# A change to a kernel

A Trainium2 kernel in raw Bass. Each change is traced through the code before it is run; then its result is given, and at the end why.

## The inputs

From the reference program:

~~~python
D_MODEL = 1024
BATCH = 1
SEQ = 512
DEPTH = 2
N_A_LAYERS = (DEPTH + 1) // 2
N_B_LAYERS = DEPTH - N_A_LAYERS
GDN_HEADS = 8
GDN_HEAD_DIM = 128
GDN_WIDTH = GDN_HEADS * GDN_HEAD_DIM
GDN_CONV = 4
GDN_CHUNK = 64
NSA_HEADS = 16
NSA_GROUPS = 4
NSA_HPG = NSA_HEADS // NSA_GROUPS
NSA_HEAD_DIM = 64
NSA_WIDTH = NSA_HEADS * NSA_HEAD_DIM
CMP_BLOCK = 32
CMP_STRIDE = 16
CMP_HIDDEN = 2 * NSA_HEAD_DIM
SEL_BLOCK = 64
TOP_N = 16
WINDOW = 512
Q_BLOCK = 128
N_BRANCHES = 3
N_KV_PARTS = 2 * N_BRANCHES
REL_BUCKETS = 32
REL_MAX_DIST = 128
MOE_GROUPS = 4
MOE_EXPERTS_PER_GROUP = 4
MOE_EXPERTS = MOE_GROUPS * MOE_EXPERTS_PER_GROUP
MOE_TOP_K = 2
MOE_HIDDEN = 256
DEEPNORM_ALPHA = (2 * DEPTH) ** 0.25
DEEPNORM_BETA = (8 * DEPTH) ** -0.25
LN_EPS = 1e-5
NORM_EPS = 1e-6
NEG_INF = -1e30
CHUNK = 64
EPS = 1e-6
NEG_INF_2 = -1e30
N_BRANCH = 3
BR_WIDTH = 512
SGU_BLOCK = 128
SGU_GROUPS = 8
SGU_GROUP_DIM = BR_WIDTH // SGU_GROUPS
MLA_HEADS = 8
MLA_NOPE = 64
MLA_ROPE = 32
MLA_V = 64
def setup_inputs(seed=0):
    out = dict(first_inputs(seed))
    for name, value in second_inputs(seed + 1).items():
        if name != "x":
            out[name + "_2"] = value
    return out
def setup_inputs(seed=0):
    import zlib
    import numpy as np
    out = dict(_drawn_inputs(seed))
    spreads = {}
    factors = {'gdn_norm_w': 6.586,
     'cmp_k_pos': 8.0,
     'cmp_v_pos': 2.831,
     'moe_b_grp': 3.454,
     'moe_b_rt': 6.01,
     'sgu_ln_b_2': 4.929,
     'mla_q_norm_g_2': 4.828,
     'mla_kv_norm_g_2': 3.101}
    for name, (base, spread) in spreads.items():
        noise = np.random.default_rng([zlib.crc32(name.encode()), seed]).standard_normal(out[name].shape)
        drawn = base * np.exp(spread * noise) if base else spread * noise
        out[name] = jnp.asarray(drawn.astype(out[name].dtype))
    for name, factor in factors.items():
        out[name] = (out[name] * factor).astype(out[name].dtype)
    return out
~~~

## The kernel

This version passes the check below. Parts that the changes do not touch are left out, as marked.

~~~python
import math
from contextlib import ExitStack
import concourse.bass as bass
import numpy as np
from concourse import mybir
F32 = mybir.dt.float32
F32R = mybir.dt.float32r
I32 = mybir.dt.int32
U32 = mybir.dt.uint32
ALU = mybir.AluOpType
ACT = mybir.ActivationFunctionType
AX = mybir.AxisListType
P = 128
T = 512
TT = T // P
D = 1024
KT = D // P
HALF = KT // 2
NEG = -1e30
GDN_H = 8
GDN_EPS = 1e-6
LN_EPS = 1e-5
ALPHA = 4 ** 0.25
LEVELS = 7
NSA_H = 16
NSA_G = 4
DH = 64
N_CMP = (T - 32) // 16 + 1
N_EXP = 16
HID = 256
class Stage:
    def __init__(self, nc, name):
        self.nc, self.name, self.sems, self.ctx = nc, name, [], ExitStack()
    def sem(self, name):
        s = self.nc.alloc_semaphore(f"{self.name}_{name}")
        self.sems.append(s)
        return s
    def sb(self, name, shape, dt=F32):
        return self.ctx.enter_context(self.nc.sbuf_tensor(f"{self.name}_{name}", shape, dt))
    def ps(self, name, banks):
        return self.ctx.enter_context(self.nc.psum_tensor(f"{self.name}_{name}", [P, banks, 512], F32))
    def __enter__(self):
        return self
    def __exit__(self, *e):
        if e[0] is None:
            self.nc.clear_and_free_semaphores(self.sems)
            self.nc.all_engine_barrier()
        self.ctx.close()
        return False
class Link:
    def __init__(self, eng, sem):
        self.eng, self.sem, self.n = eng, sem, 0
# ... lines 53 to 64 left out
class WeightSlots:
    def __init__(self, st):
        self.f = [st.sb(f"wf{u}", [P, HALF, 512]) for u in range(2)]
        self.h = [st.sb(f"wh{u}", [P, HALF, 512], F32R) for u in range(2)]
        self.l = [st.sb(f"wl{u}", [P, HALF, 512], F32R) for u in range(2)]
        self.loaded = [st.sem(f"w_loaded{u}") for u in range(2)]
        self.hi_ready = st.sem("w_hi_ready")
        self.lo_ready = st.sem("w_lo_ready")
        self.blocks, self.loads = 0, 0
class WeightRun:
    def __init__(self, slots, n, src, parts=1, cols=lambda b: 512):
        self.s, self.n, self.src, self.parts, self.cols = slots, n, src, parts, cols
# ... lines 77 to 80 left out
    def attach(self, st, banks=4):
# ... lines 82 to 90 left out
    def hi(self, act, b, u, before=None):
# ... lines 92 to 109 left out
    def load_first(self, sp):
        self.load(sp, 0)
    def hi_first(self, act, before=None):
        self.hi(act, 0, 0, before)
    def lo_first(self, pool):
        self.lo(pool, 0, (0,))
# ... lines 116 to 174 left out
def column_block(w, row0, col):
    def src(u):
        part = w[row0 + HALF * P * u:row0 + HALF * P * (u + 1), bass.ds(col, 512)]
        return [(0, part.rearrange("(k p) n -> p k n", p=P))]
    return src
def to_feature_major(g, st, src, pe_after, act_after=None):
# ... lines 181 to 230 left out
        ws = run.attach(st)
# ... lines 232 to 318 left out
        rows, spread = st.ps("rows", 1), st.ps("spread", 4)
# ... lines 320 to 361 left out
        bias, alog = st.sb("bias", [P, GDN_H]), st.sb("alog", [P, GDN_H])
# ... lines 363 to 367 left out
        p_cum, v_cum, done = st.sem("p_cum"), st.sem("v_cum"), st.sem("done")
# ... lines 369 to 419 left out
def stage_gdn_chunks(g, a, qkvz, gt, qk_t, k_dec):
    nc = g.nc
    with Stage(nc, "gchunk") as st:
# ... lines 423 to 435 left out
        with nc.Block() as block:
# ... lines 437 to 516 left out
            def _(act):
                def front(h, i, r):
# ... lines 519 to 522 left out
                    for c in range(TT):
                        col = GDN_H * c + h
                        act.activation(b["dec"][:, c, :], b["dec"][:, c, :], ACT.Exp,
                                       bias=gt["neg_gc"][:, col:col + 1]).then_inc(act_done[i], 1)
# ... lines 527 to 546 left out
            def _(dve):
                dve.wait_ge(ld, 16)
                def masked(t, lv):
# ... lines 550 to 567 left out
                    dve.tensor_tensor(flat(b["at"][:]), flat(b["decb"][:]), ps[i][:, 2, :],
                                      ALU.mult).then_inc(dve_done[i], 1)
# ... lines 570 to 622 left out
def stage_gdn_scan(g, a, qkvz, gt, qk_t, k_dec):
    nc = g.nc
    with Stage(nc, "gscan") as st:
        state = st.sb("state", [P, GDN_H, P])
        v_new = st.sb("v_new", [P, GDN_H, P])
        ps_p, ps_o, ps_s = st.ps("p", 2), st.ps("o", 2), st.ps("s", 2)
# ... lines 629 to 634 left out
        with nc.Block() as block:
# ... lines 636 to 666 left out
            def _(dve):
                for c in range(TT):
                    for half in range(2):
# ... lines 670 to 673 left out
                        dve.tensor_tensor(v_new[:, h0:h0 + 4, :],
                                          qkvz[:, 2 * GDN_H + h0:2 * GDN_H + h0 + 4, P * c:P * c + P],
                                          ps_p[:, half, :].rearrange("p (h n) -> p h n", h=4),
                                          ALU.subtract).then_inc(v_done, 1)
                    for half in range(2):
                        dve.wait_ge(s_done, 2 * c + half + 1)
                        dve.wait_ge(o_done, 2 * c + half + 1)
                        for h in range(4 * half, 4 * half + 4):
                            col = GDN_H * c + h
                            dve.scalar_tensor_tensor(state[:, h, :], state[:, h, :], gt["dlast"][:, col:col + 1],
                                                     bank(ps_s, h), ALU.mult, ALU.add).then_inc(s_out, 1)
# ... lines 685 to 693 left out
def stage_gdn_out(g, a, nxt, qkvz):
    nc = g.nc
    n = GDN_H
    with Stage(nc, "gout") as st:
# ... lines 698 to 700 left out
        rows, spread = st.ps("rows", 1), st.ps("spread", 4)
# ... lines 702 to 705 left out
        with nc.Block() as block:
# ... lines 707 to 712 left out
            def _(act):
# ... lines 714 to 719 left out
                act.activation(root[:], rows[0:n, 0, :], ACT.Sqrt, scale=1.0 / P,
                               bias=g.eps6[0:n, :]).then_inc(rooted, 1)
# ... lines 722 to 751 left out
            @block.gpsimd
            def _(pool):
                nxt.lo_first(pool)
                for r in range(n):
# ... lines 756 to 777 stand in the diff
                def body(b):
                    for t in range(TT):
                        dve.wait_ge(ws.acc_ready, b * 4 + (t + 1))
                        h = g.h[:, t, bass.ds(b * 512, 512)]
                        dve.scalar_tensor_tensor(h, h, alpha, ws.acc[:, t, :],
                                                 ALU.mult, ALU.add).then_inc(ws.evicted, 1)
                over(dve, 2, body)
def stage_norm(g, name, src, dst, gain, shift, eps, center, nxt=None):
    nc = g.nc
    with Stage(nc, name) as st:
# ... lines 788 to 793 left out
        scaled, gained, done = st.sem("scaled"), st.sem("gained"), st.sem("done")
        n_ld = 32 if shift else 16
        turn = to_feature_major(g, st, dst, lambda pe: pe.wait_ge(done, TT))
        with nc.Block() as block:
# ... lines 798 to 805 left out
            def _(dve):
                if center:
                    for t in range(TT):
                        for i in range(2):
                            dve.bn_stats(stats[:, t, i, :], src[:, t, 512 * i:512 * i + 512]).then_inc(stat, 1)
# ... lines 811 to 816 left out
                for t in range(TT):
                    if center:
                        dve.tensor_scalar(dst[:, t, :], src[:, t, :], mv[:, t, 0:1], inv[:, t:t + 1],
                                          ALU.subtract, ALU.mult).then_inc(scaled, 1)
                        dve.wait_ge(scaled, t + 1)
                        dve.tensor_tensor(dst[:, t, :], dst[:, t, :], gb[:], ALU.mult).then_inc(gained, 1)
                    else:
                        dve.scalar_tensor_tensor(dst[:, t, :], src[:, t, :], inv[:, t:t + 1], gb[:],
                                                 ALU.mult, ALU.mult).then_inc(done, 1)
                turn[2](dve)
            @block.scalar
            def _(act):
                if center:
                    act.wait_ge(agg, TT)
                    act.activation(root[:], mv[:, :, 1], ACT.Sqrt,
                                   bias=(g.eps5 if eps == LN_EPS else g.eps6)[:]).then_inc(rooted, 1)
                else:
# ... lines 834 to 837 left out
                    act.activation(root[:], mv[:, :, 1], ACT.Sqrt, scale=1.0 / D, bias=g.eps6[:]).then_inc(rooted, 1)
# ... lines 839 to 842 left out
            def _(pool):
                if center:
                    for t in range(TT):
                        pool.wait_ge(gained, t + 1)
                        pool.tensor_tensor(dst[:, t, :], dst[:, t, :], bb[:], ALU.add).then_inc(done, 1)
# ... lines 848 to 853 left out
def stage_route(g, name, a, layer, rt):
    nc = g.nc
    G, E = 4, 4
    with Stage(nc, name) as st:
# ... lines 858 to 870 left out
        blocks, incl, base = st.sb("blocks", [P, N_EXP]), st.sb("incl", [P, N_EXP]), st.sb("base", [P, N_EXP])
# ... lines 872 to 982 left out
def stage_experts(g, name, a, layer, rt):
    nc = g.nc
    wg, wu, wd = a["moe_w_gate"][layer], a["moe_w_up"][layer], a["moe_w_down"][layer]
    rows = g.moe_rows
    with Stage(nc, name) as st:
# ... lines 988 to 1022 left out
        with nc.Block() as block:
# ... lines 1024 to 1175 left out
            def _(dve):
# ... lines 1177 to 1193 left out
                def lo(j, b):
                    dve.wait_ge(w_hi[0], j * 2 + (b + 1))
                    dve.tensor_tensor(wl[0][:], wf[b][0][:], wh[0][:].bitcast(F32), ALU.subtract).then_inc(w_lo[0], 1)
# ... lines 1197 to 1202 left out
                def body(j, b, i, last_pair):
# ... lines 1204 to 1213 left out
                    dve.tensor_tensor(htl[:].rearrange("p k n -> p (k n)"), ps_t[:, 0, 0:HID],
                                      hth[:].rearrange("p k n -> p (k n)").bitcast(F32),
                                      ALU.subtract).then_inc(tl_out, 1)
# ... lines 1217 to 1227 left out
                for t in range(TT):
                    dve.tensor_scalar(g.h[:, t, :], g.h[:, t, :], ALPHA, None, ALU.mult).then_inc(scaled, 1)
# ... lines 1230 to 1235 left out
NSA_ROW = 2 * T
NSA_BIAS = 896
def stage_tables(g, a):
    nc = g.nc
    with Stage(nc, "tables") as st:
        tbl, onehot = st.sb("tbl", [32, NSA_H]), st.sb("onehot", [32, NSA_ROW])
        mask = st.sb("mask", [NSA_H, NSA_ROW])
        row = st.sb("row", [NSA_H, NSA_ROW])
        ca = st.sb("ca", [16, CA_ROW])
        ca_neg = st.sb("ca_neg", [16, CA_ROW])
        ps = st.ps("ps", 2)
        ld, mm, done, step, stored = (st.sem(x) for x in ("loaded", "mm", "done", "step", "stored"))
        with nc.Block() as block:
            @block.sync
            def _(sp):
                sp.dma_start(tbl[:], a["rel_bias"]).then_inc(ld, 16)
                sp.dma_start(onehot[:], a["c_t5_onehot"]).then_inc(ld, 16)
                sp.dma_start(mask[:], rows_of(a["c_t5_mask"], 0, NSA_ROW, NSA_H)).then_inc(ld, 16)
                sp.dma_start(ca[:, 0:2 * P + 1], a["ca_rel_bias_2"].rearrange("l h n -> (l h) n")).then_inc(ld, 16)
                sp.wait_ge(done, 2)
                sp.dma_start(g.nsa_rows, row[:]).then_inc(stored, 16)
                sp.dma_start(g.ca_rows, ca_neg[:]).then_inc(stored, 16)
                sp.wait_ge(stored, 32)
            @block.tensor
            def _(pe):
                pe.wait_ge(ld, 64)
                for j in range(2):
                    mm_ = pe.matmul(ps[0:NSA_H, j, :], tbl[:], onehot[:, 512 * j:512 * j + 512], start=True, stop=True)
                mm_.then_inc(mm, 1)
            @block.vector
            def _(dve):
                dve.wait_ge(mm, 1)
                dve.wait_ge(ld, 64)
                dve.scalar_tensor_tensor(row[:], ps[0:NSA_H].rearrange("p b n -> p (b n)"), -1.0, mask[:],
                                         ALU.mult, ALU.add).then_inc(done, 1)
                dve.tensor_copy(ca[:, 2 * P + 1:], ca[:, 2 * P:2 * P + 1].to_broadcast([16, CA_ROW - 2 * P - 1])).then_inc(step, 1)
                dve.wait_ge(step, 1)
                dve.tensor_scalar(ca_neg[:], ca[:], -1.0, None, ALU.mult).then_inc(done, 1)
def toeplitz(rows, head, width):
    n = rows.shape[1]
    return bass.AP(rows.tensor, rows.offset + head * n + n - (width + P - 1), [[1, P], [1, width]])
# ... lines 1277 to 1280 left out
def nsa_blocks(a):
    w_kv, w_in = a["nsa_w_kv"], a["nsa_w_in"][0]
    def columns(w, c0, c1):
        def src(u):
            rows = slice(HALF * P * u, HALF * P * (u + 1))
            return [(c, w[rows, x:x + 256].rearrange("(k p) n -> p k n", p=P)) for c, x in ((0, c0), (256, c1))]
# ... lines 1287 to 1293 stand in the diff
        ws = run.attach(st)
        narrow = NarrowProduct(g, st, 3 * NSA_H)
        pos_t, pos_loaded = st.sb("pos", [P, 2, 16]), st.sem("pos_loaded")
        e = st.sb("e", [P, TT, 48])
        c_loaded, g_exp, step, zeroed = st.sem("cmp_loaded"), st.sem("g_exp"), st.sem("step"), st.sem("zeroed")
        with nc.Block() as block:
            @block.sync
            def _(sp):
# ... lines 1302 to 1308 stand in the diff
                    for c in range(16):
                        sp.dma_start(n.w1[:, i, c], a[f"cmp_{x}_w1"][P * c:P * c + P, :]).then_inc(c_loaded, 16)
                for half in range(2):
                    sp.dma_start(n.w2k[:, half, :], a["cmp_k_w2"]).then_inc(c_loaded, 16)
# ... lines 1313 to 1315 left out
            def _(pe):
                narrow.multiply(pe)
                narrow.turn(pe)
                for b, (_, stationary) in enumerate(blocks):
                    ws.multiply(pe, b, g.xh, g.xl, stationary)
            @block.gpsimd
            def _(pool):
                pool.memset(n.raw[:, :, NSA_G, :], 0.0).then_inc(zeroed, 1)
                ws.lo(pool, 0, (1,))
                for b in range(1, len(blocks)):
                    ws.lo(pool, b)
# ... lines 1327 to 1333 stand in the diff
                    for u in range(2):
                        if (b, u) != (0, 0):
                            ws.hi(act, b, u)
                    if b == 0:
# ... lines 1338 to 1344 stand in the diff
                narrow.split(dve, 16)
                narrow.copy(dve)
                dve.wait_ge(g_exp, 1)
                link(dve.tensor_scalar(e[:], e[:], 1.0, None, ALU.add))
                link(dve.reciprocal(n.gate[:], e[:]))
                for b in range(len(blocks)):
                    for s in range(4):
# ... lines 1352 to 1358 left out
                        elif b == 1:
                            for grp in range(2):
                                for half in range(2):
                                    ins = dve.tensor_copy(n.kt[64 * half:64 * half + 64, s // 2, 2 * (s % 2) + grp, :],
# ... lines 1363 to 1368 left out
def stage_nsa_compress(g, a, n):
    nc = g.nc
    with Stage(nc, "ncomp") as st:
# ... lines 1372 to 1374 left out
        mm_hid, pb_done, hid_done, mm_out, done = (st.sem(x) for x in
            ("mm_hid", "pb_done", "hid_done", "mm_out", "done"))
        with nc.Block() as block:
# ... lines 1378 to 1393 left out
            def _(act):
                act.wait_ge(pb_done, 1)
                for i in range(2):
                    act.activation(hid[:, i].rearrange("p g n -> p (g n)"), ps[:, i, 0:NSA_G * N_CMP],
                                   ACT.Silu, bias=pb[:, i:i + 1]).then_inc(hid_done, 1)
            @block.vector
            def _(dve):
                dve.wait_ge(mm_hid, 1)
                dve.tensor_copy(pb[:], ps[:, 0:2, NSA_G * N_CMP]).then_inc(pb_done, 1)
                dve.wait_ge(mm_out, 1)
                dve.tensor_copy(n.kct[:].rearrange("p g n -> p (g n)"), ps[:, 2, 0:NSA_G * N_CMP]).then_inc(done, 1)
                dve.tensor_copy(n.vc[:].rearrange("p g n -> p (g n)"), ps[0:N_CMP, 3, 0:NSA_G * DH]).then_inc(done, 1)
def stage_nsa_cmp(g, a, n):
    nc = g.nc
    H4, W = 4, 16 * N_CMP
    with Stage(nc, "ncmp") as st:
        bias = [st.sb(f"bias{i}", [P, NSA_BIAS]) for i in range(4)]
# ... lines 1411 to 1415 left out
        ld, b_used, s_ready, v1, a1, p_done, t_done, out, step = (st.sem(x) for x in
            ("loaded", "b_used", "s_ready", "shifted", "exped", "p_done", "t_done", "out", "step"))
        with nc.Block() as block:
            @block.sync
            def _(sp):
                sp.dma_start(valid[:], a["c_cmp_valid"]).then_inc(ld, 16)
                for h in range(NSA_H):
                    if h >= 4:
                        sp.wait_ge(b_used, h - 3)
                    sp.dma_start(bias[h % 4][:], toeplitz(g.nsa_rows, h, NSA_BIAS)).then_inc(b_loaded[h % 4], 16)
            @block.tensor
            def _(pe):
                def scores(grp):
                    if grp >= 2:
                        pe.wait_ge(b_used, 4 * (grp - 1))
                    for hh in range(H4):
                        h = 4 * grp + hh
                        rows = slice(64 * (h % 2), 64 * (h % 2) + 64)
# ... lines 1434 to 1438 left out
                    mm.then_inc(s_ready, 1)
# ... lines 1440 to 1451 left out
            def _(dve):
                link = Link(dve, step)
                dve.wait_ge(ld, 16)
                for grp in range(NSA_G):
                    x, mm_, ll, rr = s[grp % 2], m[grp % 2], l[grp % 2], r[grp % 2]
                    dve.wait_ge(s_ready, grp + 1)
# ... lines 1458 to 1470 left out
                    for hh in range(H4):
                        ins = dve.tensor_tensor(x[:, hh], x[:, hh], mm_[:, hh].unsqueeze(2).to_broadcast([P, TT, N_CMP]),
                                                ALU.subtract)
# ... lines 1474 to 1477 left out
                    gate = n.gate[:, :, 12 * grp:12 * grp + 12].rearrange("p t (h b) -> p h t b", b=3)[:, :, :, 0]
                    link(dve.tensor_tensor(rr[:], rr[:], gate, ALU.mult))
# ... lines 1480 to 1487 left out
            def _(act):
                for grp in range(NSA_G):
                    act.wait_ge(v1, grp + 1)
                    act.activation(s[grp % 2][:], s[grp % 2][:], ACT.Exp, scale=-1.0).then_inc(a1, 1)
# ... lines 1492 to 1504 stand in the diff
        fin = finish(st)
        ps_s, ps_t, ps_o = [st.ps(f"pss{i}", nb) for i in range(2)], st.ps("pst", nb), \
            [st.ps(f"pso{i}", 1) for i in range(2)]
        m_loaded, masked = st.sem("m_loaded"), st.sem("masked")
        b_loaded = [st.sem(f"b_loaded{i}") for i in range(2)]
        s_ready, reduced, exped, normed, turned, copied, o_done, o_read, r_step = (st.sem(x) for x in
            ("s_ready", "reduced", "exped", "normed", "turned", "copied", "o_done", "o_read", "r_step"))
# ... lines 1512 to 1514 left out
        with nc.Block() as block:
            @block.sync
            def _(sp):
                if mask is not None:
                    sp.dma_start(mt[:], mask[:, 0:P]).then_inc(m_loaded, 16)
                for h in range(heads):
                    if h >= 2:
                        sp.wait_ge(reduced, TT * (h - 1))
# ... lines 1523 to 1534 stand in the diff
                    if n < U:
# ... lines 1536 to 1543 stand in the diff
                        h, i, width = unit(u)
                        pe.wait_ge(normed, u + 1)
                        if u >= 1:
                            pe.wait_ge(copied, u)
                        for b in range(nb):
                            for kt in range(i + 1):
                                mm = pe.transpose(ps_t[:, b, P * kt:P * kt + P], s[u % 3][:, b, P * kt:P * kt + P],
                                                  g.ident[:])
                        mm.then_inc(turned, 1)
                    if 0 <= n - 3:
                        u = n - 3
                        h, i, width = unit(u)
# ... lines 1556 to 1560 left out
                        parts = [(v(h, b, kt), ptb[u % 2][:, b, P * kt:P * kt + P])
                                 for b in range(nb) for kt in range(i + 1)] + extra(h, i)
                        for j, (lhs, rhs) in enumerate(parts):
# ... lines 1564 to 1566 left out
            def _(act):
                for n in range(U + 3):
                    if 0 <= n - 3 and (n - 3) % (2 * TT) == 2 * TT - 1:
                        fin.act(act, (n - 3) // (2 * TT), ps_o, o_done)
                    if 0 <= n - 2 < U:
# ... lines 1572 to 1575 left out
                        width = unit(u)[2]
                        act.activation(ptb[u % 2][:, :, 0:width], ps_t[:, :, 0:width], ACT.Copy).then_inc(copied, 1)
                    if n < U:
                        act.wait_ge(reduced, n + 1)
                        width = unit(n)[2]
                        for b in range(nb):
                            ins = act.activation(s[n % 3][:, b, 0:width], s[n % 3][:, b, 0:width], ACT.Exp, scale=-1.0,
                                                 bias=m[n % 3][:, b:b + 1], accum_out=l[n % 3][:, b:b + 1])
                        ins.then_inc(exped, 1)
            @block.vector
            def _(dve):
                for n in range(U + 3):
                    if n < U:
                        h, i, width = unit(n)
                        if mask is None:
                            dve.wait_ge(b_loaded[h % 2], 16 * (h // 2 + 1))
                        else:
                            dve.wait_ge(masked, h + 1)
                        dve.wait_ge(s_ready, n + 1)
# ... lines 1595 to 1601 left out
                    if 0 <= n - 1 < U:
                        u = n - 1
                        h, i, width = unit(u)
# ... lines 1605 to 1608 left out
                        if gate:
                            dve.tensor_tensor(r[u % 3][:], r[u % 3][:], gate(h, i), ALU.mult).then_inc(r_step, 1)
# ... lines 1611 to 1617 left out
class SplitOutput:
    def __init__(self, st, heads, hi, lo, factor=None):
        self.hi, self.lo, self.factor, self.heads = hi, lo, factor, heads
        self.hi_done, self.y_done = st.sem("hi_done"), st.sem("y_done")
        self.y = [st.sb(f"y{i}", [P, T]) for i in range(2)] if factor is not None else None
    def act(self, act, j, ps_o, o_done):
        if self.factor is None:
# ... lines 1625 to 1629 left out
    def dve(self, dve, j, ps_o, o_read):
        if self.factor is None:
            dve.wait_ge(self.hi_done, j + 1)
            dve.tensor_tensor(self.lo[:, j, :], ps_o[j % 2][:, 0, :], self.hi[:, j, :].bitcast(F32),
                              ALU.subtract).then_inc(o_read, 1)
        else:
            dve.wait_ge(self.o_done, 2 * TT * (j + 1))
            dve.tensor_tensor(self.y[j % 2][:], ps_o[j % 2][:, 0, :], self.factor[:, j, :],
                              ALU.mult).then_inc(self.y_done, 1)
            dve.wait_ge(self.hi_done, j + 1)
            dve.tensor_tensor(self.lo[:, j, :], self.y[j % 2][:], self.hi[:, j, :].bitcast(F32),
                              ALU.subtract).then_inc(o_read, 1)
# ... lines 1642 to 1650 stand in the diff
           gate=lambda h, i: n.gate[:, i, 3 * h + 1:3 * h + 3],
           extra=lambda h, i: [(n.vc[:, h // 4, :], n.pct[:, h, P * i:P * i + P])],
           finish=lambda st: SplitOutput(st, NSA_H, g.xh, g.xl))
BW = 512
BF = BW // P
MH = 8
MLA_NOPE, MLA_ROPE, MLA_QK = 64, 32, 96
MLA_SCALE = MLA_QK ** -0.5
COL = {"u": 0, "va": 512, "za": 1024, "mla": 1536, "zb": 1952, "qc": 2464, "kc": 2976, "vc": 3488,
       "zc": 4000, "g": 4512}
MLA_COLS = 256 + 128 + 32
PARTS = {"b": [("mla", False), ("zb", True)],
         "c": [("qc", True), ("kc", True), ("vc", False), ("zc", True)],
         "a": [("va", False), ("u", True), ("za", True)]}
def branch_run(slots, a, layer, part):
    w = a["w_in_2"][layer]
    def width(b):
        return MLA_COLS if PARTS[part][b][0] == "mla" else BW
    def source(b):
        c = COL[PARTS[part][b][0]]
        def src(u):
            rows = slice(HALF * P * u, HALF * P * (u + 1))
            return [(0, w[rows, c:c + width(b)].rearrange("(k p) n -> p k n", p=P))]
        return src
    return WeightRun(slots, len(PARTS[part]), source, cols=width)
# ... lines 1676 to 1679 left out
        ws = run.attach(st)
# ... lines 1681 to 1733 left out
def stage_spatial_gate(g, a, layer, s):
    nc = g.nc
    G = 8
    with Stage(nc, f"sgu{layer}") as st:
        wraw, wt = st.sb("wraw", [P, G, P]), st.sb("wt", [P, G, P])
        gain, shift = st.sb("gain", [P, BW]), st.sb("shift", [P, BW])
        bias = st.sb("bias", [P, BF, P])
# ... lines 1741 to 1822 left out
def load_latent(sp, a, layer, tiles, ld):
    uq, usw, kn, kv, gain, cq, sq_, kc, ks = tiles
# ... lines 1825 to 1828 left out
    sp.dma_start(ks[:], a["c_rope_sin"]).then_inc(ld, 16)
# ... lines 1830 to 1839 left out
def stage_latent(g, a, layer, s):
    nc = g.nc
    x = s.t["mla"]
    with Stage(nc, f"mla{layer}") as st:
        uq, usw, kn, kv, gain, cq, sq_, kc, ks = s.latent
# ... lines 1845 to 1849 left out
        ps_t, ps_q, ps_s, ps_k = st.ps("t", 2), st.ps("q", 2), st.ps("sw", 2), st.ps("k", 2)
# ... lines 1851 to 1855 left out
        with nc.Block() as block:
# ... lines 1857 to 1860 left out
            def _(act):
# ... lines 1862 to 1868 left out
                act.activation(root[:], ms[:], ACT.Sqrt, bias=g.eps6[:]).then_inc(rooted, 1)
                act.wait_ge(turned, 3)
                act.activation(xt[:, 2, :], ps_t[:, 0, :], ACT.Copy).then_inc(kv_taken, 1)
                for h in range(MH):
                    act.wait_ge(q_done, h + 1)
                    act.activation(s.mq[0:64, h, :], ps_q[0:64, h % 2, :], ACT.Copy, scale=-MLA_SCALE).then_inc(q_nope, 1)
# ... lines 1875 to 1912 left out
            def _(dve):
# ... lines 1914 to 1933 left out
                for h in range(MH):
                    ins = dve.tensor_copy(s.mk[64:96, h, :], ps_t[64:96, 1, :])
# ... lines 1936 to 1938 left out
                for h in range(MH):
                    if h < 4:
                        dve.wait_ge(k_done, h + 1)
                        dve.tensor_copy(s.mk[0:64, 2 * h, :], ps_k[0:64, h % 2, :])
                        dve.tensor_copy(s.mk[0:64, 2 * h + 1, :], ps_k[64:128, h % 2, :]).then_inc(k_out, 1)
# ... lines 1944 to 1946 left out
                    dve.wait_ge(q_nope, h + 1)
                    j = 32 * (h % 4)
                    dve.tensor_tensor(r1[64:96, :], ps_q[64:96, h % 2, :], cq[64:96, :], ALU.mult)
                    link(dve.tensor_tensor(r2[64:96, :], ps_s[j:j + 32, h // 4, :], sq_[j:j + 32, :], ALU.mult))
# ... lines 1951 to 1959 stand in the diff
           gate=None, extra=lambda h, i: [],
           finish=lambda st: SplitOutput(st, MH, s.yh[1], s.yl[1], s.t["zb"]))
# ... lines 1962 to 1970 stand in the diff
           gate=None, extra=lambda h, i: [], mask=a["c_block_bias"],
           finish=lambda st: SplitOutput(st, MH, s.yh[2], s.yl[2], s.t["zc"]))
def gate_run(slots, a, layer):
    return WeightRun(slots, 6, lambda r: column_block(a["w_in_2"][layer], 0, COL["g"] + 512 * r))
def stage_merge(g, a, layer, s, run, nxt):
    nc = g.nc
    wb = a["w_branch_2"][layer]
    with Stage(nc, f"merge{layer}") as st:
        ws = run.attach(st)
# ... lines 1980 to 1982 left out
        gate, prod = st.sb("gate", [P, 4, T]), st.sb("prod", [P, 2, T])
# ... lines 1984 to 1988 left out
        with nc.Block() as block:
# ... lines 1990 to 2017 left out
            def _(pool):
                ws.lo(pool, 0, (1,))
                for r in range(6):
# ... lines 2021 to 2023 left out
                    pool.tensor_tensor(wl[:], wf[:], wh[:].bitcast(F32), ALU.subtract).then_inc(lo_ready, 1)
                nxt.lo_first(pool)
            @block.scalar
            def _(act):
# ... lines 2028 to 2034 left out
                for r in range(6):
# ... lines 2036 to 2041 left out
                    for f in range(4):
# ... lines 2043 to 2045 left out
                        act.activation(gate[:, f, :], ws.acc[:, f, :], ACT.Sigmoid,
                                       bias=gb[:, n, 4 * j + f:4 * j + f + 1]).then_inc(ws.evicted, 1)
# ... lines 2048 to 2053 left out
            def _(dve):
                for r in range(6):
                    n, j = r // 2, r % 2
                    for f in range(4):
# ... lines 2058 to 2061 left out
                        if n == 0:
                            dve.tensor_tensor(out, gate[:, f, :], ps_b[:, f, :], ALU.mult).then_inc(b_out, 1)
                        else:
                            dve.tensor_tensor(prod[:, f % 2, :], gate[:, f, :], ps_b[:, f, :], ALU.mult).then_inc(b_out, 1)
                            dve.wait_ge(b_out, c)
                            dve.tensor_tensor(out, out, prod[:, f % 2, :], ALU.add).then_inc(added, 1)
                for k in range(KT):
                    dve.wait_ge(hi_done, k + 1)
                    dve.tensor_tensor(g.xl[:, k, :], merged[:, k, :], g.xh[:, k, :].bitcast(F32),
                                      ALU.subtract).then_inc(lo_done, 1)
def stage_branch_out(g, a, layer, run, nxt, store):
    nc = g.nc
    with Stage(nc, f"bout{layer}") as st:
        ws = run.attach(st)
# ... lines 2076 to 2080 left out
        with nc.Block() as block:
# ... lines 2082 to 2101 left out
            def _(act):
# ... lines 2103 to 2120 left out
                act.activation(root[:], ms[:, 0, :], ACT.Sqrt, scale=1.0 / D, bias=g.eps6[:]).then_inc(rooted, 1)
# ... lines 2122 to 2142 left out
def branch_layer(g, a, layer, runs, nxt, store):
    nc = g.nc
    with ExitStack() as part:
        def psb(name, shape, dt=F32, ctx=part):
            return ctx.enter_context(nc.sbuf_tensor(f"br{layer}_{name}", shape, dt))
# ... lines 2148 to 2157 left out
            s.mq, s.mk = psb("mq", [MLA_QK, MH, T], ctx=inner), psb("mk", [MLA_QK, MH, T], ctx=inner)
# ... lines 2159 to 2180 left out
def consts():
# ... lines 2182 to 2194 left out
        same = (i[:, None] // (2 * s)) == (i[None, :] // (2 * s))
# ... lines 2196 to 2214 left out
    half = MLA_ROPE // 2
    inv = np.float32(10000.0) ** (-np.arange(half, dtype=np.float32) / np.float32(half))
    ang = (np.arange(T, dtype=np.float32)[:, None] * inv[None, :]).astype(np.float32)
    cos, sin = np.cos(ang).astype(np.float32), np.sin(ang).astype(np.float32)
    c["c_rope_cos"] = np.ascontiguousarray(cos.reshape(TT, P, half).transpose(1, 0, 2))
    c["c_rope_sin"] = np.ascontiguousarray(sin.reshape(TT, P, half).transpose(1, 0, 2))
    scale = np.float32(-MLA_SCALE)
# ... lines 2222 to 2228 stand in the diff
        def psb(name, shape):
            return part.enter_context(nc.sbuf_tensor("nsa_" + name, shape, F32))
        n.qt, n.kt = psb("qt", [P, NSA_H // 2, T]), psb("kt", [P, 2, NSA_G, T])
# ... lines 2232 to 2247 stand in the diff
    with ExitStack() as part:
        rt = Globals()
        def psb(name, shape, dt=F32):
            return part.enter_context(nc.sbuf_tensor(f"rt{layer}_{name}", shape, dt))
# ... lines 2252 to 2256 left out
def ffn_norm(g, a, layer, nxt):
    stage_norm(g, f"ffn_ln{layer}", g.h, g.h, (a["ln_ffn_g"], layer * D), (a["ln_ffn_b"], layer * D), LN_EPS, True, nxt)
def program(nc, a, dump=None, stop=None):
    with ExitStack() as ctx:
        g = Globals()
        g.nc = nc
        def sb(name, shape, dt=F32):
            return ctx.enter_context(nc.sbuf_tensor(name, shape, dt))
# ... lines 2265 to 2268 left out
        g.moe_rows = nc.dram_tensor("moe_rows", (MAX_BLOCKS * P, D), F32, kind="Internal").ap()
# ... lines 2270 to 2294 left out
        with ExitStack() as part:
            def psb(name, shape, dt=F32):
                return part.enter_context(nc.sbuf_tensor(name, shape, dt))
# ... lines 2298 to 2302 left out
            with Stage(nc, "in_weights") as region:
                slots = WeightSlots(region)
                run = WeightRun(slots, 8, lambda b: column_block(a["gdn_w_in"][0], 0, b * 512))
                stage_load(g, a, run)
                stage_gdn_project(g, a, run, qkvz, ab)
# ... lines 2308 to 2311 left out
            with ExitStack() as inner:
                qk_t = inner.enter_context(nc.sbuf_tensor("qk_t", [P, GDN_H, T], F32))
                k_dec = inner.enter_context(nc.sbuf_tensor("k_dec", [P, GDN_H, T], F32))
# ... lines 2315 to 2318 left out
            with Stage(nc, "gdn_out_weights") as region:
                run = WeightRun(WeightSlots(region), 2, lambda b: column_block(a["gdn_w_o"][0], 0, b * 512))
                stage_gdn_out(g, a, run, qkvz)
                stage_out_proj(g, "gwo", run, ALPHA)
        stage_norm(g, "ln0", g.h, g.h, (a["ln_mix_g"], 0), (a["ln_mix_b"], 0), LN_EPS, True)
# ... lines 2324 to 2338 stand in the diff
        with Stage(nc, "branch_weights") as region:
            slots = WeightSlots(region)
            runs = [layer_runs(slots, a, layer) for layer in range(2)]
            ffn_norm(g, a, 1, runs[0]["b"])
            branch_layer(g, a, 0, runs[0], runs[1]["b"], None)
            branch_layer(g, a, 1, runs[1], None, a["out"][0])
IN_NAMES = [
    "x", "gdn_w_in", "gdn_conv_w", "gdn_a_log", "gdn_dt_bias", "gdn_norm_w", "gdn_w_o", "nsa_w_kv", "cmp_k_pos",
    "cmp_k_w1", "cmp_k_w2", "cmp_v_pos", "cmp_v_w1", "cmp_v_w2", "nsa_w_in", "nsa_w_o", "rel_bias", "ln_mix_g",
# ... lines 2348 to 2364 left out
~~~

## The check

Each version is built for the chip and then run in the instruction-level simulator with its race detector on. The run must end, and the outputs must be finite and agree with the reference within bounds. A version can fail by a data race, a semaphore race, a deadlock, NaN or inf, wrong values, a read of memory that it has not written, or a refusal by the build. The simulator fills memory that was never written with NaN and refuses most reads of bytes that still belong to an earlier tile.

## Change 1, to the kernel above

~~~diff
--- before.py
+++ after.py
@@ -756,22 +756,28 @@
                     pool.wait_ge(hi_done, r + 1)
                     pool.tensor_tensor(g.xl[:, r, :], y[r % 2][:], g.xh[:, r, :].bitcast(F32),
                                        ALU.subtract).then_inc(lo_done, 1)
-def stage_out_proj(g, name, run, alpha):
+def stage_out_proj(g, name, run, alpha, begun=True):
     nc = g.nc
     with Stage(nc, name) as st:
         ws = run.attach(st)
         with nc.Block() as block:
             @block.sync
             def _(sp):
+                if not begun:
+                    ws.load_first(sp)
                 ws.load_rest(sp)
             @block.tensor
             def _(pe):
                 over(pe, 2, lambda b: ws.multiply(pe, b, g.xh, g.xl, False))
             @block.gpsimd
             def _(pool):
+                if not begun:
+                    ws.lo_first(pool)
                 ws.lo_rest(pool)
             @block.scalar
             def _(act):
+                if not begun:
+                    ws.hi_first(act)
                 ws.hi_rest(act)
             @block.vector
             def _(dve):
@@ -1287,7 +1293,7 @@
         return src
     return [(columns(w_kv, 0, 256), True), (columns(w_kv, 512, 1024), True), (columns(w_kv, 768, 1280), False),
             (columns(w_in, 0, 256), True), (columns(w_in, 512, 768), True)]
-def stage_nsa_project(g, a, run, nxt, n):
+def stage_nsa_project(g, a, run, n):
     nc = g.nc
     w_in, blocks = a["nsa_w_in"][0], nsa_blocks(a)
     with Stage(nc, "nproj") as st:
@@ -1302,7 +1308,6 @@
                 sp.dma_start(narrow.w[:], w_in[:, NSA_H * DH:].rearrange("(k p) n -> p k n", p=P)).then_inc(narrow.loaded, 16)
                 for b in range(1, len(blocks)):
                     ws.load(sp, b)
-                nxt.load_first(sp)
                 for i, x in enumerate("kv"):
                     pos = a[f"cmp_{x}_pos"].rearrange("l d -> (l d)").rearrange("(c p) -> p c", p=P)
                     sp.dma_start(pos_t[:, i, :], pos, allow_slow_non_contiguous=True).then_inc(pos_loaded, 16)
@@ -1327,7 +1332,6 @@
                 pool.wait_ge(zeroed, 1)
                 pool.wait_ge(pos_loaded, 32)
                 pool.tensor_copy(n.raw[:, :, NSA_G, 0:32:2], pos_t[:]).then_inc(zeroed, 1)
-                nxt.lo_first(pool)
             @block.scalar
             def _(act):
                 for b in range(len(blocks)):
@@ -1338,7 +1342,6 @@
                         act.wait_ge(narrow.turned, 1)
                         act.activation(e[:].rearrange("p t n -> p (t n)"), narrow.out, ACT.Exp,
                                        scale=-1.0).then_inc(g_exp, 1)
-                nxt.hi_first(act, before=ws)
             @block.vector
             def _(dve):
                 link = Link(dve, step)
@@ -1492,13 +1495,17 @@
                     for hh in range(H4):
                         act.wait_ge(t_done, 4 * grp + hh + 1)
                         act.activation(n.pct[:, 4 * grp + hh, :], pt[0:N_CMP, hh, :], ACT.Copy).then_inc(out, 1)
-def attend(g, name, heads, branches, q, k, v, bias_rows, bias_width, bias, gate, extra, finish, mask=None):
+def attend(g, name, heads, branches, rows, krows, shared, q, k, v, bias_rows, bias_width, bias, gate, extra, finish,
+           mask=None):
     nc = g.nc
     nb = branches
     U = heads * TT
     with Stage(nc, name) as st:
         s = [st.sb(f"s{i}", [P, nb, T]) for i in range(3)]
         m, l, r = ([st.sb(f"{x}{i}", [P, nb]) for i in range(3)] for x in "mlr")
+        qs = [st.sb(f"qs{i}", [P, 2, T], F32R) for i in range(2)]
+        ks = [st.sb(f"ks{i}", [P, nb, 2, T], F32R) for i in range(2)]
+        part_hi, split = st.sem("part_hi"), st.sem("split")
         ptb = [st.sb(f"pt{i}", [P, nb, T]) for i in range(2)]
         bt = [st.sb(f"bias{i}", [P, bias_width]) for i in range(2)]
         mt = st.sb("mask", [P, P]) if mask is not None else None
@@ -1523,12 +1530,34 @@
                     sp.dma_start(bt[h % 2][:], bias_rows(h)).then_inc(b_loaded[h % 2], 16)
             @block.gpsimd
             def _(pool):
-                if mask is not None:
-                    pool.wait_ge(m_loaded, 16)
-                    for h in range(heads):
+                parts = 0
+                def halves(src, dst):
+                    nonlocal parts
+                    if parts:
+                        pool.wait_ge(split, parts)
+                    pool.tensor_copy(dst[:, 0, :], src).then_inc(part_hi, 1)
+                    parts += 1
+                    pool.wait_ge(part_hi, parts)
+                    pool.tensor_tensor(dst[:, 1, :], src, dst[:, 0, :].bitcast(F32),
+                                       ALU.subtract).then_inc(split, 1)
+                for h in range(heads):
+                    if h % shared == 0:
+                        j = h // shared
+                        if j >= 2:
+                            pool.wait_ge(s_ready, TT * shared * (j - 1))
+                        for b in range(nb):
+                            halves(k(h, b), ks[j % 2][krows(h), b])
+                    if h >= 2:
+                        pool.wait_ge(s_ready, TT * (h - 1))
+                    halves(q(h), qs[h % 2][rows(h)])
+                    if mask is not None:
+                        if h == 0:
+                            pool.wait_ge(m_loaded, 16)
                         pool.wait_ge(b_loaded[h % 2], 16 * (h // 2 + 1))
                         diag = bt[h % 2][:, 0:P]
+                        pool.wait_ge(split, parts)
                         pool.tensor_tensor(diag, diag, mt[:], ALU.add).then_inc(masked, 1)
+                        pool.wait_ge(masked, h + 1)
             @block.tensor
             def _(pe):
                 for n in range(U + 3):
@@ -1536,8 +1565,13 @@
                         h, i, width = unit(n)
                         if n >= 2:
                             pe.wait_ge(reduced, n - 1)
+                        if i == 0:
+                            pe.wait_ge(split, h + 1 + nb * (h // shared + 1))
+                        qq, kk = qs[h % 2], ks[h // shared % 2]
                         for b in range(nb):
-                            mm = pe.matmul(ps_s[n % 2][:, b, 0:width], q(h, i), k(h, b, width), start=True, stop=True)
+                            for j, (x, y) in enumerate(((0, 0), (0, 1), (1, 0))):
+                                mm = pe.matmul(ps_s[n % 2][:, b, 0:width], qq[rows(h), x, P * i:P * i + P],
+                                               kk[rows(h), b, y, 0:width], start=(j == 0), stop=(j == 2))
                         mm.then_inc(s_ready, 1)
                     if 0 <= n - 2 < U:
                         u = n - 2
@@ -1642,9 +1676,9 @@
 def stage_nsa_attend(g, a, n):
     def half(h):
         return slice(64 * (h % 2), 64 * (h % 2) + 64)
-    attend(g, "natt", NSA_H, 2,
-           q=lambda h, i: n.qt[half(h), h // 2, P * i:P * i + P],
-           k=lambda h, b, w: n.kt[half(h), b, h // 4, 0:w],
+    attend(g, "natt", NSA_H, 2, rows=half, krows=lambda h: slice(0, P), shared=NSA_H // NSA_G,
+           q=lambda h: n.qt[half(h), h // 2, :],
+           k=lambda h, b: n.kt[:, b, h // 4, :],
            v=lambda h, b, kt: n.v[:, kt, 256 * b + DH * (h // 4):256 * b + DH * (h // 4) + DH],
            bias_rows=lambda h: toeplitz(g.nsa_rows, h, NSA_BIAS), bias_width=NSA_BIAS,
            bias=lambda t, h, i, w: backwards(t, 384 - P * i, w),
@@ -1951,9 +1985,9 @@
                     dve.tensor_tensor(s.mq[64:96, h, :], r1[64:96, :], r2[64:96, :], ALU.add).then_inc(q_rope, 1)
                     dve.wait_ge(q_rope, h + 1)
 def stage_latent_attend(g, a, layer, s):
-    attend(g, f"matt{layer}", MH, 1,
-           q=lambda h, i: s.mq[:, h, P * i:P * i + P],
-           k=lambda h, b, w: s.mk[:, h, 0:w],
+    attend(g, f"matt{layer}", MH, 1, rows=lambda h: slice(0, MLA_QK), krows=lambda h: slice(0, MLA_QK), shared=1,
+           q=lambda h: s.mq[:, h, :],
+           k=lambda h, b: s.mk[:, h, :],
            v=lambda h, b, kt: s.mv[:, kt, 64 * h:64 * h + 64],
            bias_rows=lambda h: a["c_block_bias"], bias_width=T,
            bias=lambda t, h, i, w: backwards(t, 384 - P * i, w),
@@ -1962,9 +1996,9 @@
 def stage_band_attend(g, a, layer, s):
     def half(h):
         return slice(64 * (h % 2), 64 * (h % 2) + 64)
-    attend(g, f"batt{layer}", MH, 1,
-           q=lambda h, i: s.t["qc"][half(h), h // 2, P * i:P * i + P],
-           k=lambda h, b, w: s.t["kc"][half(h), h // 2, 0:w],
+    attend(g, f"batt{layer}", MH, 1, rows=half, krows=half, shared=1,
+           q=lambda h: s.t["qc"][half(h), h // 2, :],
+           k=lambda h, b: s.t["kc"][half(h), h // 2, :],
            v=lambda h, b, kt: s.t["vc"][:, kt, 64 * h:64 * h + 64],
            bias_rows=lambda h: toeplitz(g.ca_rows, MH * layer + h, T), bias_width=T,
            bias=lambda t, h, i, w: backwards(t, 384 - P * i, w),
@@ -2222,7 +2256,7 @@
     c["c_ropeq_cos"] = np.tile(np.concatenate([cos.T, cos.T]) * scale, (4, 1))
     c["c_ropeq_sin"] = np.tile(np.concatenate([-sin.T, sin.T]) * scale, (4, 1))
     return c
-def nsa_layer(g, a, run, out_run):
+def nsa_layer(g, a):
     nc = g.nc
     with ExitStack() as part:
         n = Globals()
@@ -2232,16 +2266,22 @@
         n.v, n.gate = psb("v", [P, TT, 2 * NSA_G * DH]), psb("gate", [P, TT, 3 * NSA_H])
         n.kct, n.vc = psb("kct", [P, NSA_G, N_CMP]), psb("vc", [N_CMP, NSA_G, DH])
         with ExitStack() as inner:
+            region = inner.enter_context(Stage(nc, "nsa_weights"))
+            blocks = nsa_blocks(a)
+            run = WeightRun(WeightSlots(region), len(blocks), lambda b: blocks[b][0], parts=2)
+            ffn_norm(g, a, 0, run)
+            stage_tables(g, a)
             n.raw, n.w1, n.w2k, n.w2v = (inner.enter_context(nc.sbuf_tensor("nsa_" + x, shape, F32)) for x, shape in
                                          (("raw", [P, 2, NSA_G + 1, T]), ("w1", [P, 2, 16, P]),
                                           ("w2k", [P, 2, DH]), ("w2v", [P, DH])))
-            stage_nsa_project(g, a, run, out_run, n)
+            stage_nsa_project(g, a, run, n)
             stage_nsa_compress(g, a, n)
         n.pct = psb("pct", [N_CMP, NSA_H, T])
         stage_nsa_cmp(g, a, n)
         stage_nsa_attend(g, a, n)
-    stage_out_proj(g, "nwo", out_run, ALPHA)
-def nsa_norm(g, a):
+    with Stage(nc, "nsa_out_weights") as region:
+        run = WeightRun(WeightSlots(region), 2, lambda b: column_block(a["nsa_w_o"][0], 0, b * 512))
+        stage_out_proj(g, "nwo", run, ALPHA, begun=False)
     stage_norm(g, "ln1", g.h, g.h, (a["ln_mix_g"], D), (a["ln_mix_b"], D), LN_EPS, True)
 def moe_layer(g, a, layer):
     nc = g.nc
@@ -2324,15 +2364,7 @@
         dumped("h0", g.h[:])
         moe_layer(g, a, 0)
         dumped("h1", g.h[:])
-        with Stage(nc, "nsa_weights") as region:
-            slots = WeightSlots(region)
-            blocks = nsa_blocks(a)
-            run = WeightRun(slots, len(blocks), lambda b: blocks[b][0], parts=2)
-            out_run = WeightRun(slots, 2, lambda b: column_block(a["nsa_w_o"][0], 0, b * 512))
-            ffn_norm(g, a, 0, run)
-            stage_tables(g, a)
-            nsa_layer(g, a, run, out_run)
-        nsa_norm(g, a)
+        nsa_layer(g, a)
         dumped("h2", g.h[:])
         moe_layer(g, a, 1)
         dumped("h3", g.h[:])
~~~

### Trace

1. The hunks in order.
- `stage_out_proj`: new `begun`; when false it issues `load_first`, `lo_first`, `hi_first` itself.
- `stage_nsa_project` (four hunks): `nxt` and its three prefetch calls go.
- `attend` header: new F32R tiles `qs` [P,2,T] ×2, `ks` [P,nb,2,T] ×2, semaphores `part_hi`, `split`.
- `attend` Pool body: `halves` writes hi and lo of q and k; the mask add moves into the head loop.
- `attend` PE body: waits on `split`; three accumulating matmuls per branch into `ps_s`.
- Three callers: `rows`, `krows`, `shared`, whole-row `q` and `k`.
- `nsa_layer`: the `nsa_weights` Stage opens inside `inner`; new `nsa_out_weights` Stage; `nsa_norm` merges in.
- `program`: the old region is replaced by `nsa_layer(g, a)`.

2. Removed waits. `nxt.hi_first(act, before=ws)` ordered reuse of shared slots against the earlier run. The out run now has fresh `WeightSlots` with fresh semaphores, and every `Stage.__exit__` before it ends in `all_engine_barrier()`. That barrier closes the reuse. `hi_first(act)` takes `before=None`, its default. The new calls go through `ws`, the result of `run.attach(st)`; the body of `attach` is left out.

3. SBUF in the `nsa_weights` region, per partition. Slots: 6 × 8 KiB = 48 KiB, held here before too. `qt` 16, `kt` 16, `v` 8 KiB and small tiles are now also live during `ffn_norm` and `stage_tables`, whose tiles are smaller than the `raw` 20 + `w1` 16 KiB that follow. `inner` releases `raw`..`w2v` first and the region last, in reverse order of entry. In `natt`, `qs` adds 2 × 4 KiB and `ks` 2 × 8 KiB: 24 KiB added against 48 KiB freed. In `matt` and `batt` growth is 8 + 8 = 16 KiB with nothing freed; the globals are left out, so no total can be formed.

4. The `split` count in `natt` (nb=2, shared=4, TT=4). h=0: two k pairs and one q pair, `split`=3; PE waits `0+1+2*1`=3. h=1: 4, PE waits `2+2`=4. h=4: k twice and q, 9; PE waits `5+2*2`=9. h=15: 16+8=24; PE waits `16+2*4`=24. For nb=1, shared=1: h=0 gives 2, wait 2; h=7 gives 16, wait `8+8`. Each `halves` waits `split >= parts` before its copy and `part_hi >= parts` before its subtract, so increments are chained one at a time and each value has one meaning.

5. Slot reuse. Can Pool overwrite `qs[h%2]` while PE still reads head h-2? h=2 waits `s_ready >= 4`, the four units of head 0. h=15 waits 56, the end of head 13. `ks[j%2]` at j=2 waits `4*4*1`=16, heads 0 to 3; j=3 waits 32. `s_ready` rides on the last matmul of a unit, and the Trainium skill, "TensorE: Matmul & The Clock Gate", states that matmuls end in program order. Both slots are covered.

6. Cycles. Pool at head h needs PE through head h-2, and PE at head h-1 needs only `split` from head h-1. In `batt`, Pool at h=2 waits `b_loaded[0] >= 32`; SP issues that load after `reduced >= 4`; DVE reaches that with `masked >= 1` and `s_ready` 1 to 4, all produced earlier. `masked` is now waited after each increment. No wait depends on a later one.

7. Who writes what PE reads? `natt`: `ks` is written on partitions 0:128 and read on `half(h)`; the printed `n.kt` copy fills both halves. `qs[h%2][half(h)]` is written and read on the same 64 rows. `batt`: `ks[h%2][half(h)]` likewise. `matt`: rows 0:96 of `mq` and `mk`, written as 0:64 and 64:96 in `stage_latent`. Pool now reads all 512 columns of k, which unit i=3 read before at width 512 if `unit` returns `P*(i+1)`; `unit` is left out. Pool's two inputs start on the same partition in each case.

8. PSUM groups. Branch b writes bank b of `ps_s[n%2]`, `start` at j=0 and `stop` at j=2, and the group ends before the next branch opens. In `natt` and `batt` even heads use row tile 0 and odd heads row tile 64; the change of head falls between consecutive n, which use different tensors, and `reduced >= n-1` guards the same tensor two units on. No bank is shared across row tiles at once.

9. Operand legality of the matmuls. Both operands are F32R, with contraction 64 or 96 partitions, 128 stationary columns, width 128 to 512, output from partition 0. The Trainium skill, "PSUM — Partial Sum Buffer", notes that float32r matmuls force the full column group; the output here spans all 128 partitions, which fits. For a float32r matmul on a 64-row tile at partition 64, or on 96 rows, the Trainium skill does not say. This stays open.

10. Operand legality on Pool. `pool.tensor_tensor(dst[:, 1, :], ...)` writes F32R from SBUF inputs only, the form of `g.xl` in `stage_gdn_out`. `pool.tensor_copy(dst[:, 0, :], src)` is a new form: an F32 to F32R converting copy on GpSimd. No printed line shows a hi part made on Pool; the weight runs route `hi` through `act`. Whether GpSimd may do this conversion, the Trainium skill does not say. If the copy did not round, lo would be 0 and the scores would carry float32r precision only; if it rounds, hi·hi + hi·lo + lo·hi drops only the lo·lo term.

11. Neighbours on Pool. Copy, subtract and mask add are each separated by a wait: `part_hi`, then `split`, then `pool.wait_ge(split, parts)` before the add and `masked >= h+1` after it. The add touches `bt[h%2][:, 0:P]`, loaded under `b_loaded` and read by DVE under `masked`. Head h's add can run during head h-1, which uses the other `bt` slot.

12. Weighing. Steps 4 to 8 and 11 find no race, cycle or unwritten read on the printed lines. The open points are refusals at build: float32r matmuls on partial row tiles (step 9), the converting copy on Pool (step 10), and 16 KiB more SBUF in `matt` and `batt` (step 3). None is shown to fail by a printed line or a stated rule. The riskiest new access is the PE read of `qs` and `ks`, closed by `pe.wait_ge(split, h + 1 + nb * (h // shared + 1))`, with reuse closed by the two `s_ready` waits. The forecast is a pass, with a build refusal as the main alternative.

Verdict before the run: it passes the check (chance of passing: 60 in 100).

### Result

The version passed the check.

## Why change 1 passed

A near version failed with a data race:

~~~text
RaceCondition: Serialization hazard (Pool instruction with Q7 core 0 reading SBUF partitions 64-79 then Pool instruction with Q7 core 4 reading SBUF partitions 64-79): the earlier instruction is Pool instruction #117 and engine Pool is only synchronized with Pool instructions through #116 when the current instruction issues; two Q7 cores both reading, or both writing, the same 16 SBUF partitions at the same time can corrupt data and hang the Pool engine (seen on trn2 hardware). Make the Pool engine wait for the earlier instruction's completion before it issues the current one.
Earlier instruction:
[cut]
~~~

From that version to this one (the hunks that bear on the fault; 3 others are left out):

~~~diff
--- before.py
+++ after.py
@@ -1532,11 +1532,13 @@
             def _(pool):
                 parts = 0
-                def halves(src, dst, done=None):
+                def halves(src, dst):
                     nonlocal parts
+                    if parts:
+                        pool.wait_ge(split, parts)
                     pool.tensor_copy(dst[:, 0, :], src).then_inc(part_hi, 1)
                     parts += 1
                     pool.wait_ge(part_hi, parts)
                     pool.tensor_tensor(dst[:, 1, :], src, dst[:, 0, :].bitcast(F32),
-                                       ALU.subtract).then_inc(split if done else part_lo, 1)
+                                       ALU.subtract).then_inc(split, 1)
                 for h in range(heads):
                     if h % shared == 0:
@@ -1554,5 +1556,7 @@
                         pool.wait_ge(b_loaded[h % 2], 16 * (h // 2 + 1))
                         diag = bt[h % 2][:, 0:P]
+                        pool.wait_ge(split, parts)
                         pool.tensor_tensor(diag, diag, mt[:], ALU.add).then_inc(masked, 1)
+                        pool.wait_ge(masked, h + 1)
             @block.tensor
             def _(pe):
~~~

The weak place is Pool's own stream in `attend`, where the start partition changes between neighbouring instructions. The message gives the rule: two Q7 cores must not read, or write, the same 16 partitions at once. The Trainium skill, "GPSIMD Engine Reference", states that consecutive Pool instructions do not hold the cores in step.

Cores count from the operand's start partition. In `natt` an odd head's q has `rows=half`, start 64, so core 0 reads 64-79. The k split has `krows=lambda h: slice(0, P)`, start 0, so core 4 reads 64-79. In the near version `halves` waited only on `part_hi`, which covers the copy and not the subtract after it. That fits "synchronized through #116" with #117 still open. The pair is likely head 3's subtract and the first k copy of head 4, where j=1 and no `s_ready` wait stands between them.

Here every subtract increments `split`, and `if parts: pool.wait_ge(split, parts)` holds each copy until the previous subtract completes. In `batt` the mask add starts at 0 beside odd heads at 64; `pool.wait_ge(split, parts)` before it and `pool.wait_ge(masked, h + 1)` after it close both sides. Removing only those two is not run. The pass settles nothing about the chip.

The trace in hindsight. One clause is too strong: step 6 says PE at head h-1 needs only `split`, but PE also waits on `reduced`, which in `batt` rests on `masked` from Pool's add for that head; the finding of no cycle still holds. Step 11 decided it, finding a wait between each pair of neighbouring Pool instructions, but it never named the hazard, the start partition changing between 0 and 64. Step 4 credited `pool.wait_ge(split, parts)` with clean semaphore values alone, and step 12 ranked the PE read riskiest. The counts hold on recount: `split` 3, 4, 9, 24, 2, 16; `s_ready` 4, 56, 16, 32; 24 KiB against 48.

Left-out lines carried step 2 (`attach`), step 3 (the `stage_norm` tiles, `CA_ROW`) and step 7 (`unit`, part of the `n.kt` copy). The pass settles, for build and simulator, the legality questions of steps 9 and 10 and the 16 KiB of step 3; it does not show whether Pool's copy rounds.

To carry over. Where a change adds Pool compute instructions whose operands start on different partitions, such as 64 and then 0, list for each neighbouring pair which core reaches which 16 partitions, and check that the later one waits on the earlier one's completion, even when both only read and the tensors differ.
